# Branch-m projection returned from paired seven-product form to four plain products, with the first mLSTM head group transposed on the PE

A Trainium2 kernel in Tile, reviewed for correctness before it was run.

## The reference

~~~python
import math
import jax, jax.numpy as jnp
from jax import lax
import numpy as np
D_MODEL = 2048
BATCH = 1
SEQ = 256
DEPTH = 1
M_HEADS = 8
M_QK_DIM = 128
M_V_DIM = 256
M_CHUNK = 64
CONV_K = 4
M_QK = M_HEADS * M_QK_DIM
M_V = M_HEADS * M_V_DIM
D_HEADS = 8
D_QK_DIM = 128
D_V_DIM = 2 * D_QK_DIM
D_Q = D_HEADS * 2 * D_QK_DIM
D_V = D_HEADS * D_V_DIM
Q_BLOCK = 128
D_FF = -(-8 * D_MODEL // 768) * 256
EPS = 1e-6
IN_SIZES = (M_QK, M_QK, M_V, M_V, M_HEADS, M_HEADS, D_Q, D_Q, D_V, D_MODEL, D_MODEL)
N_IN = sum(IN_SIZES)
kernel_name = "hybrid_mlstm_diffattn_gated_block"
def rmsnorm(x, w):
    xf = x.astype(jnp.float32)
    y = xf * lax.rsqrt(jnp.mean(xf * xf, axis=-1, keepdims=True) + EPS)
    return (y * w.astype(jnp.float32)).astype(x.dtype)
def head_rmsnorm(x, w):
    B, S, H, d = x.shape
    xf = x.astype(jnp.float32)
    y = xf * lax.rsqrt(jnp.mean(xf * xf, axis=-1, keepdims=True) + EPS)
    return y.reshape(B, S, H * d) * w.astype(jnp.float32)
def split_in(proj):
    outs, off = [], 0
    for n in IN_SIZES:
        outs.append(proj[..., off:off + n])
        off += n
    return outs
def causal_dwconv(u, w, b):
    C = u.shape[-1]
    y = lax.conv_general_dilated(u, w[:, None, :].astype(u.dtype), window_strides=(1,),
                                 padding=[(CONV_K - 1, 0)],
                                 dimension_numbers=('NWC', 'WIO', 'NWC'),
                                 feature_group_count=C)
    return y + b.astype(u.dtype)
def mlstm_chunkwise(q, k, v, ig, lf):
    B, S, H, dk = q.shape
    dv = v.shape[-1]
    nc = S // M_CHUNK
    def chunks(t):
        t = t.reshape((B, nc, M_CHUNK) + t.shape[2:])
        return t.transpose((1, 0, 3, 2) + tuple(range(4, t.ndim)))
    tril = jnp.tril(jnp.ones((M_CHUNK, M_CHUNK), dtype=bool))
    def step(carry, xs):
        C, n, m = carry
        qc, kc, vc, igc, lfc = xs
        b = jnp.cumsum(lfc, axis=-1)
        log_d = jnp.where(tril, b[..., :, None] - b[..., None, :] + igc[..., None, :], -jnp.inf)
        log_inter = b + m[..., None]
        m_row = jnp.maximum(log_inter, jnp.max(log_d, axis=-1))
        dmat = jnp.exp(log_d - m_row[..., None])
        inter = jnp.exp(log_inter - m_row)
        s = jnp.einsum('bhld,bhsd->bhls', qc, kc) * dmat
        num = jnp.einsum('bhls,bhsv->bhlv', s, vc) + inter[..., None] * jnp.einsum('bhvd,bhld->bhlv', C, qc)
        den = jnp.sum(s, axis=-1) + inter * jnp.einsum('bhd,bhld->bhl', n, qc)
        h = num / jnp.maximum(jnp.abs(den), jnp.exp(-m_row))[..., None]
        bL = b[..., -1]
        log_w = bL[..., None] - b + igc
        m_new = jnp.maximum(bL + m, jnp.max(log_w, axis=-1))
        w = jnp.exp(log_w - m_new[..., None])
        decay = jnp.exp(bL + m - m_new)
        C_new = decay[..., None, None] * C + jnp.einsum('bhl,bhlv,bhld->bhvd', w, vc, kc)
        n_new = decay[..., None] * n + jnp.einsum('bhl,bhld->bhd', w, kc)
        return (C_new, n_new, m_new), h
    init = (jnp.zeros((B, H, dv, dk), jnp.float32), jnp.zeros((B, H, dk), jnp.float32),
            jnp.zeros((B, H), jnp.float32))
    _, hs = lax.scan(step, init, (chunks(q), chunks(k), chunks(v), chunks(ig), chunks(lf)))
    return hs.transpose(1, 0, 3, 2, 4).reshape(B, S, H, dv)
def diff_attention(q, k, v, lam):
    B, S, H, _, d = q.shape
    dv = v.shape[-1]
    nb = S // Q_BLOCK
    kt = k.transpose(0, 2, 3, 1, 4)
    vt = v.transpose(0, 2, 1, 3)
    qb = (q * (d ** -0.5)).reshape(B, nb, Q_BLOCK, H, 2, d).transpose(1, 0, 3, 4, 2, 5)
    kpos = jnp.arange(S)
    def block(args):
        qblk, start = args
        s = jnp.einsum('bhcqd,bhckd->bhcqk', qblk, kt).astype(jnp.float32)
        qpos = start + jnp.arange(Q_BLOCK)
        mask = kpos[None, :] <= qpos[:, None]
        p = jax.nn.softmax(jnp.where(mask, s, -jnp.inf), axis=-1)
        a = p[:, :, 0] - lam * p[:, :, 1]
        return jnp.einsum('bhqk,bhkv->bhqv', a.astype(v.dtype), vt)
    out = lax.map(block, (qb, jnp.arange(nb, dtype=jnp.int32) * Q_BLOCK))
    return out.transpose(1, 0, 3, 2, 4).reshape(B, S, H, dv)
def hybrid_mixer(h, w_in, conv_w, conv_b, b_ig, b_fg, m_norm_w, lq1, lk1, lq2, lk2,
                 d_norm_w, w_bm, w_bd, w_out, lam_init):
    B, S, _ = h.shape
    proj = h @ w_in
    mq, mk, mv, mo, mi, mf, dq, dk, dv, gm, gd = split_in(proj)
    qk = jax.nn.silu(causal_dwconv(jnp.concatenate([mq, mk], axis=-1), conv_w, conv_b))
    q = qk[..., :M_QK].reshape(B, S, M_HEADS, M_QK_DIM).astype(jnp.float32)
    k = qk[..., M_QK:].reshape(B, S, M_HEADS, M_QK_DIM).astype(jnp.float32) * (M_QK_DIM ** -0.5)
    v = mv.reshape(B, S, M_HEADS, M_V_DIM).astype(jnp.float32)
    ig = (mi + b_ig).astype(jnp.float32)
    lf = jax.nn.log_sigmoid((mf + b_fg).astype(jnp.float32))
    hm = mlstm_chunkwise(q, k, v, ig, lf)
    hm = jax.nn.sigmoid(mo) * head_rmsnorm(hm, m_norm_w).astype(h.dtype)
    lam = (jnp.exp(jnp.sum(lq1.astype(jnp.float32) * lk1.astype(jnp.float32)))
           - jnp.exp(jnp.sum(lq2.astype(jnp.float32) * lk2.astype(jnp.float32))) + lam_init)
    hd = diff_attention(dq.reshape(B, S, D_HEADS, 2, D_QK_DIM), dk.reshape(B, S, D_HEADS, 2, D_QK_DIM),
                        dv.reshape(B, S, D_HEADS, D_V_DIM), lam)
    hd = (head_rmsnorm(hd, d_norm_w) * (1.0 - lam_init)).astype(h.dtype)
    y = jax.nn.sigmoid(gm) * (hm @ w_bm) + jax.nn.sigmoid(gd) * (hd @ w_bd)
    return y @ w_out
def swiglu(h, w_gate, w_up, w_down):
    return (jax.nn.silu(h @ w_gate) * (h @ w_up)) @ w_down
def setup_inputs(seed: int = 0) -> dict:
    key = jax.random.key(seed)
    ks = jax.random.split(key, 24)
    nrm = lambda k, shape, s: jax.random.normal(k, shape, jnp.float32) * s
    L = DEPTH
    f_bias = jnp.linspace(3.0, 6.0, M_HEADS, dtype=jnp.float32)[None, :] + nrm(ks[6], (L, M_HEADS), 0.1)
    return {
        "x": nrm(ks[0], (BATCH, SEQ, D_MODEL), 1.0),
        "attn_norm_w": 1.0 + nrm(ks[1], (L, D_MODEL), 0.02),
        "w_in": nrm(ks[2], (L, D_MODEL, N_IN), D_MODEL ** -0.5),
        "conv_w": nrm(ks[3], (L, CONV_K, 2 * M_QK), CONV_K ** -0.5),
        "conv_b": nrm(ks[4], (L, 2 * M_QK), 0.01),
        "b_igate": nrm(ks[5], (L, M_HEADS), 0.1),
        "b_fgate": f_bias,
        "mlstm_norm_w": 1.0 + nrm(ks[7], (L, M_V), 0.02),
        "lambda_q1": nrm(ks[8], (L, D_QK_DIM), 0.1),
        "lambda_k1": nrm(ks[9], (L, D_QK_DIM), 0.1),
        "lambda_q2": nrm(ks[10], (L, D_QK_DIM), 0.1),
        "lambda_k2": nrm(ks[11], (L, D_QK_DIM), 0.1),
        "diff_norm_w": 1.0 + nrm(ks[12], (L, D_V), 0.02),
        "w_branch_m": nrm(ks[13], (L, M_V, D_MODEL), M_V ** -0.5),
        "w_branch_d": nrm(ks[14], (L, D_V, D_MODEL), D_V ** -0.5),
        "w_out": nrm(ks[15], (L, D_MODEL, D_MODEL), D_MODEL ** -0.5),
        "ffn_norm_w": 1.0 + nrm(ks[16], (L, D_MODEL), 0.02),
        "w_ffn_gate": nrm(ks[17], (L, D_MODEL, D_FF), D_MODEL ** -0.5),
        "w_ffn_up": nrm(ks[18], (L, D_MODEL, D_FF), D_MODEL ** -0.5),
        "w_ffn_down": nrm(ks[19], (L, D_FF, D_MODEL), D_FF ** -0.5),
        "final_norm_w": 1.0 + nrm(ks[20], (D_MODEL,), 0.02),
    }
def reference(x, attn_norm_w, w_in, conv_w, conv_b, b_igate, b_fgate, mlstm_norm_w,
              lambda_q1, lambda_k1, lambda_q2, lambda_k2, diff_norm_w, w_branch_m, w_branch_d,
              w_out, ffn_norm_w, w_ffn_gate, w_ffn_up, w_ffn_down, final_norm_w):
    for l in range(DEPTH):
        lam_init = 0.8 - 0.6 * math.exp(-0.3 * l)
        h = rmsnorm(x, attn_norm_w[l])
        x = x + hybrid_mixer(h, w_in[l], conv_w[l], conv_b[l], b_igate[l], b_fgate[l], mlstm_norm_w[l],
                             lambda_q1[l], lambda_k1[l], lambda_q2[l], lambda_k2[l], diff_norm_w[l],
                             w_branch_m[l], w_branch_d[l], w_out[l], lam_init)
        h = rmsnorm(x, ffn_norm_w[l])
        x = x + swiglu(h, w_ffn_gate[l], w_ffn_up[l], w_ffn_down[l])
    return rmsnorm(x, final_norm_w)
_drawn_inputs = setup_inputs
def setup_inputs(seed=0):
    import zlib
    import numpy as np
    out = dict(_drawn_inputs(seed))
    spreads = {}
    factors = {'attn_norm_w': 2.947,
     'conv_b': 62.071,
     'b_igate': 200.0,
     'mlstm_norm_w': 81.374,
     'lambda_k1': 2.859,
     'diff_norm_w': 64.996,
     'ffn_norm_w': 12.69,
     'final_norm_w': 23.781}
    for name, (base, spread) in spreads.items():
        noise = np.random.default_rng([zlib.crc32(name.encode()), seed]).standard_normal(out[name].shape)
        drawn = base * np.exp(spread * noise) if base else spread * noise
        out[name] = __import__('jax').numpy.asarray(drawn.astype(out[name].dtype))
    for name, factor in factors.items():
        out[name] = (out[name] * factor).astype(out[name].dtype)
    return out
~~~

## The kernel before

This version deadlocked:

~~~text
DeadlockException: Deadlock detected!
Tile hmTh3_3436 (needed by I-3441, InstTensorCopy from kernel.py::227) is waiting for a slot of tag 'c4' of pool 'c4p' (bufs=23); all of that tag's slots are held by across_3326, hmTh0_2091, hmTh1_2476, hmTh2_3079, hmTl0_2092, hmTl1_2477, hmTl2_3080, hmTsh0_2146, hmTsl0_2147, lamt_3412, scaled_3438, xth0_142, xth1_193, xth2_257, xth3_326, xtl0_143, xtl1_194, xtl2_258, xtl3_327, y0_2828, y1_3042, y2_3248, y3_3397.
Tile wr_bm0_3535 (needed by I-3536, InstDMACopy from kernel.py::366) is waiting for a slot of tag 'wr' of pool 'wp' (bufs=4); all of that tag's slots are held by wr_bm0_3273, wr_bm0_3367, wr_bm0_3427, wr_bm0_3491.
If the tiles on a line above must be live at the same time, raise bufs= for their tag or give some of them another tag.
  line 1138, in kernel: with _tile.TileContext(nc) as tc:
~~~

Parts that the change does not touch are left out, as marked.

~~~python
import math
import concourse.bass as bass
import concourse.tile as tile
from concourse import mybir
from concourse._compat import with_exitstack
from concourse.masks import make_identity
F32 = mybir.dt.float32
F32R = mybir.dt.float32r
I32 = mybir.dt.int32
AF = mybir.ActivationFunctionType
ALU = mybir.AluOpType
AX = mybir.AxisListType
P = 128
S = 256
TT = S // P
D = 2048
NK = D // P
NH = 8
DK = 128
DV = 256
DFF = 5632
CONV_K = 4
EPS = 1e-6
LAM_INIT = 0.8 - 0.6 * math.exp(-0.3 * 0)
NEG = -1.0e30
OFF_MQ, OFF_MK, OFF_MV, OFF_MO = 0, 1024, 2048, 4096
OFF_MI = 6144
OFF_DQ, OFF_DK, OFF_DV = 6160, 8208, 10256
OFF_GM, OFF_GD = 12304, 14352
N_C4 = 23
N_T2 = 9
N_RAW = 4
AHEAD = 4
TURN_OUT, TURN_BACK = 2, 10
ORDER = (
    "mq0 mk0 mo0 mo1 mv0 mv1 mq1 mk1 mo2 mo3 mv2 mv3 gm0 gm1 gm2 gm3 bm0 bm2 "
    "dq0 dk0 dv0 dq1 dk1 dv1 dq2 dk2 dv2 dq3 dk3 dv3 gd0 gd1 gd2 gd3 bd0 bd2"
)
N_WARM = (6, 2)
SHORT = set()
TURN = {"q0", "k0", "hm0", "hm1", "hm2", "hm3", "dq", "dk", "hd0", "hd1", "hd2", "hd3", "y", "x1", "g"}
@with_exitstack
def hybrid_block(ctx, tc, x, attn_norm_w, w_in, conv_w, conv_b, b_igate, b_fgate, mlstm_norm_w,
                 lambda_q1, lambda_k1, lambda_q2, lambda_k2, diff_norm_w, w_branch_m, w_branch_d,
                 w_out, ffn_norm_w, w_ffn_gate, w_ffn_up, w_ffn_down, final_norm_w, out):
    nc = tc.nc
    PS = bass.MemoryType.PSUM
    traced0 = len(nc.cur_bb.bb.instructions)
    cp = ctx.enter_context(tc.tile_pool(name="cp", bufs=1))
    wp = ctx.enter_context(tc.tile_pool(name="wp", bufs=5))
    c4p = ctx.enter_context(tc.tile_pool(name="c4p", bufs=N_C4))
    vap = ctx.enter_context(tc.tile_pool(name="vap", bufs=4))
    smp = ctx.enter_context(tc.tile_pool(name="smp", bufs=4))
    drp = ctx.enter_context(tc.tile_pool(name="drp", bufs=3, space=bass.MemoryType.DRAM))
    bankp = ctx.enter_context(tc.tile_pool(name="bankp", bufs=8, space=PS))
    def c4(shape, name, dt=F32):
        return c4p.tile(shape, dt, tag="c4", name=name)
    def c4v(shape, name, dt=F32):
        return vap.tile(shape, dt, tag="va", name=name)
    def small(shape, name, dt=F32, bufs=4):
        return smp.tile(shape, dt, tag=name, name=name, bufs=bufs)
    def t2(shape, name, dt=F32):
        return smp.tile(shape, dt, tag="t2", name=name, bufs=N_T2)
    def bank(name, shape=(P, 512)):
        return bankp.tile(list(shape), F32, tag="bank", name=name)
    def at():
        return bank("ps_at")
    class Side:
        def __init__(self):
            self.active, self.lanes, self.n = [], {}, 0
        def spawn(self, gen):
            t = [0, gen, False]
            self.active.append(t)
            return t
        def across(self, lane, kind, *rest):
            gen = across_task(kind, *rest)
            if kind in TURN and kind not in SHORT:
                self.spawn(gen)
            else:
                self.push(lane, gen)
        def push(self, lane, gen):
            self.lanes.setdefault(lane, []).append(gen)
        def tick(self):
            self.n += 1
            for q in self.lanes.values():
                if q and (not isinstance(q[0], list)):
                    q[0] = self.spawn(q[0])
            for t in list(self.active):
                if t[0] > 0:
                    t[0] -= 1
                    continue
                try:
                    t[0] = next(t[1]) or 0
                except StopIteration:
                    t[2] = True
                    self.active.remove(t)
                    for q in self.lanes.values():
                        if q and q[0] is t:
                            q.pop(0)
        def until(self, cond, what=""):
            while not cond():
                self.tick()
    side = Side()
    class Split:
        def __init__(self, n4, name, sums=()):
            self.hi, self.lo, self.ready, self.name = [None] * n4, [None] * n4, [False] * n4, name
# ... lines 107 to 136 left out
    def transpose_half(src, dst, g, pr, scale_col=None):
        hi, lo = dst.hi[g], dst.lo[g]
        ps = bank("ps_tr", (P, 2, S))
        for j in range(2):
            for tt in range(TT):
                nc.tensor.transpose(ps[:, j, tt * P:(tt + 1) * P], src(tt, 2 * pr + j), ident)
        if scale_col is None:
            h = hi[:, 2 * pr:2 * pr + 2]
            nc.scalar.copy(out=h, in_=ps)
            nc.vector.tensor_tensor(out=lo[:, 2 * pr:2 * pr + 2], in0=ps, in1=h.bitcast(F32),
                                    op=ALU.subtract)
        else:
# ... lines 149 to 151 left out
            for j in range(2):
                k = 2 * pr + j
                nc.vector.scalar_tensor_tensor(out=lo[:, k], in0=ps[:, j], scalar=scale_col(4 * g + k),
                                               in1=hi[:, k].bitcast(F32), op0=ALU.mult, op1=ALU.subtract)
    def across_task(kind, tile, dst, g, scale_col=None, rate=2):
        if kind in SHORT:
            yield from turn_short_task(tile, dst, g, scale_col, rate)
        elif kind in TURN:
            yield from turn_task(tile, dst, g, scale_col, rate)
        else:
# ... lines 162 to 177 left out
    def turn_short_task(src, dst, g, scale_col=None, rate=2):
# ... lines 179 to 182 left out
        for k in range(0, 4, 2):
            if scale_col is None:
                nc.scalar.copy(out=hi[:, k:k + 2], in_=t[:, k:k + 2])
                nc.vector.tensor_tensor(out=lo[:, k:k + 2], in0=t[:, k:k + 2], in1=hi[:, k:k + 2].bitcast(F32),
# ... lines 187 to 197 left out
    def turn_task(src, dst, g, scale_col=None, rate=2):
# ... lines 199 to 204 left out
        d = drp.tile([4, 32, 4, 256], F32, tag="d", name="across")
# ... lines 206 to 213 left out
        hi, lo = dst.alloc(g)
        z = None if scale_col is None else c4([P, 4, S], "scaled")
        for k in range(0, 4, 2):
            def i(k, n):
                return t[:, :, TT * k:TT * (k + n)].rearrange("p a u s -> p u a s")
            def o(x, k, n):
                return x[:, k:k + n].rearrange("p k (t a s) -> p (k t) a s", t=TT, s=32)
            if scale_col is None:
                nc.scalar.copy(out=o(hi, k, 2), in_=i(k, 2))
                nc.vector.tensor_tensor(out=o(lo, k, 2), in0=i(k, 2), in1=o(hi, k, 2).bitcast(F32), op=ALU.subtract)
# ... lines 224 to 231 left out
        if g in dst.sums:
            yield
            if z is None:
                dst.add_up(g, lambda tt, h: t[:, :, 4 * h:4 * h + 4].rearrange("p a (j t) s -> p t j a s", t=TT)[:, tt])
            else:
# ... lines 237 to 239 left out
    class Product:
        def __init__(self, xt, w, c0, kts, name, done, first_kt=0):
            self.xt, self.done, self.name, self.k0, self.c0, self.kts = xt, done, name, first_kt, c0, kts
            self.w = w.rearrange("(kt p) n -> p kt n", p=P)
            self.groups = [kts[i:i + 4] for i in range(0, len(kts), 4)]
            self.hooks, self.ahead, self.by_token, self.steps = {}, AHEAD, False, {}
    SEVEN = (("P3", (0, 1), None, (0, 1)), ("P1", (0, 0), None, (0, 0)), ("P2", (1, 0), None, "d"),
             ("P4", (1, 0), (1, 1), "a"), ("P5", (1, 1), (0, 1), "b"), ("P6", (0, 1), (1, 0), "c"),
             ("P7", (0, 0), (0, 1), (1, 0)))
    class Op:
        def __init__(self, pair, chunk, raw, half, add, uses, frees):
            self.pair, self.chunk, self.raw, self.half, self.add = pair, chunk, raw, half, add
            self.uses, self.frees, self.added, self.parts = uses, frees, False, None
        def sum_up(self):
# ... lines 254 to 257 left out
        def split(self):
            self.sum_up()
            r = feed.raw[self.raw][:, 2 * self.half:2 * self.half + 2]
            hi = wp.tile([P, 2, 512], F32R, tag="wh", name=f"wh_{self.pair.name}")
            lo = wp.tile([P, 2, 512], F32R, tag="wl", name=f"wl_{self.pair.name}")
# ... lines 263 to 268 left out
            for g in self.frees:
                del feed.raw[g]
                feed.load()
    class Pair:
        def __init__(self, xt, wa, ca, wb, cb, chunks, sums, name, post, first_chunk=0):
            self.xt, self.chunks, self.sums, self.name, self.post, self.g0 = xt, chunks, sums, name, post, first_chunk
            self.cols = [(w.rearrange("(kt p) n -> p kt n", p=P), c) for w, c in ((wa, ca), (wb, cb))]
            self.banks, self.finished, self.ahead = {}, {}, AHEAD
        def plan(self, feed):
            keys, sevens, plain = {}, [], []
            for ch in self.chunks:
                if ch in self.sums:
                    for i, (bank_, (blk, h), add, x) in enumerate(SEVEN):
                        frees = [(ch, 1)] if i == 5 else [(ch, 0)] if i == 6 else []
                        sevens.append((ch, (ch, blk), h, add and ((ch, add[0]), add[1]), [(bank_, x)], frees))
                else:
                    for blk in range(2):
                        for h in range(2):
                            uses = [((("P1", "P7"), ("P2", "P8"))[blk][t], (t, h)) for t in range(TT)]
                            plain.append((ch, (ch, blk), h, None, uses, [(ch, blk)] if h else []))
            order = sorted([((i + 0.5) / len(l), n, x) for n, l in enumerate((sevens, plain)) for i, x in enumerate(l)],
                           key=lambda t: t[:2])
            order = [x for _, _, x in order]
            self.ops = []
            for ch, raw, h, add, uses, frees in order:
                if raw not in keys:
                    keys[raw] = len(feed.groups)
                    feed.groups.append((self, raw))
                self.ops.append(Op(self, ch, keys[raw], h, add and (keys[add[0]], add[1]), uses,
                                   [keys[f] for f in frees]))
            feed.units += self.ops
            names = [b for op in self.ops for b, _ in op.uses]
            self.left = {b: 2 * names.count(b) for b in names}
        def source(self, raw):
            ch, blk = raw
            w_, c = self.cols[blk]
            return w_[:, 4 * ch:4 * ch + 4, c:c + 512]
        def run(self):
            side.push("post", self.post(self))
            u0 = feed.units.index(self.ops[0])
            for n, op in enumerate(self.ops):
                feed.split_to(u0 + n + self.ahead)
                g = op.chunk - self.g0
                side.until(lambda: self.xt.ready[g], self.name)
                hi, lo = op.parts
                for j in range(2):
                    for b, x in op.uses:
# ... lines 316 to 318 left out
                        self.left[b] -= 1
                        three(self.banks[b], self.xt.quarter(g, x, j), (hi[:, j], lo[:, j]), first, self.left[b] == 0)
                        if self.left[b] == 0:
                            self.finished[b] = side.n
                    if len(op.uses) == 2 or j == 1:
                        side.tick()
        def after(self, b, ticks):
            while b not in self.finished or side.n < self.finished[b] + ticks:
                yield
    def quarters(pair):
        def op(o, i0, i1, op_):
            nc.vector.tensor_tensor(out=o, in0=i0, in1=i1, op=op_)
# ... lines 331 to 345 left out
    class Feed:
# ... lines 347 to 359 left out
        def load(self, hook=None):
# ... lines 361 to 363 left out
            raw = wp.tile([P, 4, 512], F32, tag="wr", name=f"wr_{p.name}", bufs=N_RAW)
# ... lines 365 to 375 left out
        def split(self, step=2):
# ... lines 377 to 382 left out
            if i == 0:
                if p.by_token:
                    hi, lo = c4([P, 2, 512], "wht", F32R), c4([P, 2, 512], "wlt", F32R)
                else:
                    hi = wp.tile([P, 2, 512], F32R, tag="wh", name=f"wh_{p.name}")
                    lo = wp.tile([P, 2, 512], F32R, tag="wl", name=f"wl_{p.name}")
# ... lines 389 to 457 left out
    def mean_sq(ss, n, parts, name):
# ... lines 459 to 463 left out
        return v2
    def square_sum(src, acc):
        junk = t2([P, 512], "junk")
        nc.scalar.activation(out=junk[:, 0:src.shape[-1]], in_=src, func=AF.Square, accum_out=acc)
    allk = list(range(NK))
    XT = Split(4, "xt")
    xs, rs1 = {}, []
# ... lines 471 to 473 left out
    def load_x(c, i, n):
        m = 512 // n
        t = c4([P, TT, m], f"x{c}")
        nc.sync.dma_start(out=t, in_=x_v[c][:, :, i * m:(i + 1) * m])
        xs.setdefault(c, []).append(t)
    def x_cols(c, k):
        n = len(xs[c])
# ... lines 481 to 488 left out
    ident = cp.tile([P, P], F32, name="ident")
# ... lines 490 to 492 left out
    mask_st = cp.tile([P, S], F32, name="mask_st")
    mask_ts = cp.tile([P, P], F32, name="mask_ts")
# ... lines 495 to 500 left out
    nw = cp.tile([P, 80], F32, name="nw")
    cw = cp.tile([P, 64], F32, name="cw")
# ... lines 503 to 532 left out
    def start_hook(kt):
        def f():
# ... lines 535 to 543 left out
            if kt == 14:
                feed.split_to(first.unit0 + 8)
                x_squares(3)
                rs1.append(rsqrt(mean_sq(ssx, TT, D, "x"), TT, "x"))
                feed.split_to(first.unit0 + 9)
        return f
    params = []
    def param_task():
# ... lines 552 to 560 left out
        nc.vector.tensor_copy(out=cw, in_=ps[:, 128:192])
        params.append(True)
    def tokens_of(acc, name):
        tok = c4([P, TT, 512], f"tok_{name}")
        for tt in range(TT):
            nc.scalar.activation(out=tok[:, tt], in_=acc[tt], func=AF.Identity, scale=r1(tt))
        return tok
    def values_of(acc, hi, lo):
        for tt in range(TT):
            a = acc[tt].rearrange("p (h d) -> p h d", d=DV)
            nc.scalar.activation(out=hi[:, tt, :, 0:DV], in_=a, func=AF.Identity, scale=r1(tt))
            nc.vector.scalar_tensor_tensor(out=lo[:, tt, :, 0:DV], in0=a, scalar=r1(tt),
                                           in1=hi[:, tt, :, 0:DV].bitcast(F32), op0=ALU.mult, op1=ALU.subtract)
    def sigmoid_of(acc, dst):
        for tt in range(TT):
            nc.scalar.activation(out=dst[:, tt], in_=acc[tt], func=AF.Sigmoid, scale=r1(tt))
    gt = {}
    wg_raw = []
# ... lines 579 to 585 left out
    def gates_task():
# ... lines 587 to 610 left out
        ps = at()
        for kt in allk:
            wk = wgs[kt // 8][:, kt % 8]
            nc.tensor.matmul(ps[:, 0:S], lhsT=wk, rhs=XT.hi[kt // 4][:, kt % 4], start=(kt == 0), stop=False)
# ... lines 615 to 639 left out
        nMh = cp.tile([NH, S], F32R, name="nMh")
        nMl = cp.tile([NH, S], F32R, name="nMl")
# ... lines 642 to 649 left out
        At = cp.tile([P, TT, NH], F32, name="At")
        Et = cp.tile([P, TT, NH], F32, name="Et")
# ... lines 652 to 655 left out
    def conv_task(tok, ft0, dst):
# ... lines 657 to 659 left out
        dst.alloc(0)
        if dst.name in TURN:
            t = c4([P, 4, S], "turned")
            yield from turn(tok, t)
        for pr in range(2):
            y = t2([P, 2, S], "cv")
            if dst.name in TURN:
                ps = t[:, 2 * pr:2 * pr + 2]
            else:
# ... lines 669 to 695 left out
    LOW, HIGH, ALL = slice(0, P), slice(P, S), slice(0, S)
# ... lines 697 to 702 left out
        nc.vector.tensor_tensor(out=nm[:, 0:S], in0=nb[:, 0:S], in1=mask_st, op=ALU.add)
        nc.vector.tensor_tensor(out=nm[:, S:384], in0=nb[:, P:S], in1=mask_st[:, 0:P], op=ALU.add)
        yield 1
        nc.scalar.activation(out=nm[:, 0:S], in_=nm[:, 0:S], func=AF.Exp, bias=At[:, 0, h:h + 1])
        nc.scalar.activation(out=nm[:, S:384], in_=nm[:, S:384], func=AF.Exp, bias=At[:, 1, h:h + 1])
        yield 1
        sc = at()
        three(sc[:, 0:S], parts_of(k, h4, LOW), parts_of(q, h4, ALL), True, True)
        three(sc[:, S:384], parts_of(k, h4, HIGH), parts_of(q, h4, HIGH), True, True)
        pt = t2([P, 384], "pt")
        nc.vector.scalar_tensor_tensor(out=pt, in0=sc[:, 0:384], scalar=DK ** -0.5, in1=nm,
                                       op0=ALU.mult, op1=ALU.mult)
        yield 1
        ph = t2([P, 384], "ph", F32R)
        pl = t2([P, 384], "pl", F32R)
        nc.scalar.copy(out=ph, in_=pt)
        nc.vector.tensor_tensor(out=pl, in0=pt, in1=ph.bitcast(F32), op=ALU.subtract)
        yield 6
        os = [at() for tt in range(TT)]
        for tt in range(TT):
            blocks = [(0, 0)] if tt == 0 else [(P, 0), (S, 1)]
            for i, (c, sb) in enumerate(blocks):
                three(os[tt][:, 0:DV + 2], (ph[:, c:c + P], pl[:, c:c + P]), (va[0][:, sb, j], va[1][:, sb, j]),
                      i == 0, i == len(blocks) - 1)
        dn = small([P, TT, 2], "dn")
        for tt, o in enumerate(os):
            nc.vector.tensor_scalar(out=dn[:, tt, 0:1], in0=o[:, DV:DV + 1], scalar1=-1.0, scalar2=None, op0=ALU.mult)
        for tt, o in enumerate(os):
            nc.vector.tensor_scalar(out=dn[:, tt, 1:2], in0=o[:, DV:DV + 1], scalar1=dn[:, tt, 0:1],
                                    scalar2=Et[:, tt, h:h + 1], op0=ALU.max, op1=ALU.max)
        nc.vector.reciprocal(out=dn[:, :, 1:2], in_=dn[:, :, 1:2])
        for tt, o in enumerate(os):
            nc.vector.tensor_scalar(out=hraw[:, tt, j], in0=o[:, 0:DV], scalar1=dn[:, tt, 1:2], scalar2=None,
                                    op0=ALU.mult)
        yield 2
        for tt in range(TT):
            square_sum(hraw[:, tt, j], ssq[:, 2 * tt + j:2 * tt + j + 1])
    def norm_pair(ssq, name, gain=1.0):
        v = small([P, 4], "nv")
        nc.vector.tensor_scalar(out=v, in0=ssq, scalar1=1.0 / (DV * gain * gain), scalar2=EPS / (gain * gain),
                                op0=ALU.mult, op1=ALU.add)
        return rsqrt(v, 4, f"n{name}")
    hmT = Split(4, "hmT", {0})
    so = {}
    def mlstm_group(g, q, k, va):
        while not (gt and q.ready[0] and k.ready[0]):
            yield
        hraw = c4([P, TT, 2, DV], "hraw")
        ssq = small([P, 4], "ssq")
        ts = []
        for j in range(2):
            ts.append(side.spawn(mlstm_head(2 * g + j, 2 * (g % 2) + j, q, k, va, j, hraw, ssq)))
            yield 3
        while not (all(t[2] for t in ts) and g in so):
            yield
        yield 1
        rs = norm_pair(ssq, "m")
        yield 1
        for tt in range(TT):
            for j in range(2):
                nc.vector.scalar_tensor_tensor(out=hraw[:, tt, j], in0=hraw[:, tt, j],
                                               scalar=rs[:, 2 * tt + j:2 * tt + j + 1],
                                               in1=so[g][:, tt, j * DV:(j + 1) * DV],
                                               op0=ALU.mult, op1=ALU.mult)
            yield
        del so[g]
        yield 2
        side.across("across", f"hm{g}", hraw.rearrange("p t h d -> p t (h d)"), hmT, g, mn_col, 1 if g < 2 else 2)
    qk = {}
    def conv_done(side_name, half):
        def f(acc):
            tok = tokens_of(acc, "cv")
            dst = Split(1, f"{side_name}{half}")
            qk[side_name] = dst
            side.push("conv", conv_task(tok, (0 if side_name == "q" else 8) + 4 * half, dst))
        return f
    def mv_done(g):
        def f(acc):
            hi = vap.tile([P, TT, 2, DV + 2], F32R, tag="va", name="vah")
            lo = vap.tile([P, TT, 2, DV + 2], F32R, tag="va", name="val")
            values_of(acc, hi, lo)
            for tt in range(TT):
                nc.gpsimd.tensor_copy(out=hi[:, tt, :, DV:DV + 2], in_=one0[:, 0])
                nc.gpsimd.tensor_copy(out=lo[:, tt, :, DV:DV + 2], in_=one0[:, 1])
            side.push("groups", mlstm_group(g, qk["q"], qk["k"], (hi, lo)))
        return f
    def mo_done(g):
        def f(acc):
            t = c4([P, TT, 512], "so")
            sigmoid_of(acc, t)
            so[g] = t
        return f
    ys, sgd = [], []
    def gate_done(dst, name):
        def f(acc):
            t = c4([P, TT, 512], name)
            sigmoid_of(acc, t)
            dst.append(t)
        return f
    def bm_post(c):
        def task(pair):
            for got in quarters(pair):
                if got is None:
                    yield
                    continue
                t, j, q = got
                nc.vector.tensor_tensor(out=ys[c + j][:, t], in0=q, in1=ys[c + j][:, t], op=ALU.mult)
        return task
    nlam = cp.tile([P, 1], F32, name="nlam")
    def lambda_task():
        lamt = c4([P, 4, DK], "lamt")
        for i, l in enumerate((lambda_q1, lambda_k1, lambda_q2, lambda_k2)):
            nc.sync.dma_start(out=lamt[:, i], in_=l[0].partition_broadcast(P))
        yield 8
        lsum = small([P, 2], "lsum", bufs=1)
        for i in range(2):
            nc.vector.tensor_tensor(out=lamt[:, 2 * i], in0=lamt[:, 2 * i], in1=lamt[:, 2 * i + 1], op=ALU.mult)
            nc.vector.tensor_reduce(out=lsum[:, i:i + 1], in_=lamt[:, 2 * i], axis=AX.X, op=ALU.add)
        yield 1
        lexp = small([P, 2], "lexp", bufs=1)
        nc.scalar.activation(out=lexp, in_=lsum, func=AF.Exp)
        yield 1
        nc.vector.scalar_tensor_tensor(out=nlam, in0=lexp[:, 1:2], scalar=-LAM_INIT, in1=lexp[:, 0:1],
                                       op0=ALU.add, op1=ALU.subtract)
    SCL = DK ** -0.5
    hdT = Split(4, "hdT", {0})
    def diff_head(j, q, k, dv, hd, ssq):
        prs, zss = [], []
        for tt in range(TT):
            n = P * (tt + 1)
            sc = bank("ps_at", (P, 2, S))
            pr = t2([P, 2, S], "pr")
            mx = small([P, 2], "mx")
            for c in range(2):
                three(sc[:, c, 0:n], parts_of(q, 2 * j + c, slice(tt * P, (tt + 1) * P)),
                      parts_of(k, 2 * j + c, slice(0, n)), True, True)
            if tt:
                nc.scalar.copy(out=pr[:, :, 0:P], in_=sc[:, :, 0:P])
            for c in range(2):
                nc.vector.tensor_tensor(out=pr[:, c, n - P:n], in0=sc[:, c, n - P:n], in1=mask_ts, op=ALU.add)
            nc.vector.tensor_reduce(out=mx, in_=pr[:, :, 0:n], axis=AX.X, op=ALU.max)
            nc.vector.tensor_scalar(out=mx, in0=mx, scalar1=-SCL, scalar2=None, op0=ALU.mult)
            yield 1
            zs = small([P, 2], "zs")
            for c in range(2):
                nc.scalar.activation(out=pr[:, c, 0:n], in_=pr[:, c, 0:n], func=AF.Exp, scale=SCL,
                                     bias=mx[:, c:c + 1], accum_out=zs[:, c:c + 1])
            prs.append(pr)
            zss.append(zs)
        yield 1
        for tt in range(TT):
# ... lines 854 to 884 left out
    def diff_group(g, q, k, dv):
# ... lines 886 to 890 left out
        for j in range(2):
            ts.append(side.spawn(diff_head(j, q, k, dv, hd, ssq)))
            yield 2
        while not all(t[2] for t in ts):
# ... lines 895 to 902 left out
        yield 2
        side.across("across", f"hd{g}", hd.rearrange("p t h d -> p t (h d)"), hdT, g, dn_col)
    def feat_done(side_name):
        def f(acc):
            tok = tokens_of(acc, "dqk")
            dst = Split(1, f"d{side_name}")
            qk[side_name] = dst
            side.across("conv", "d" + side_name, tok, dst, 0)
        return f
    def dv_done(g):
        def f(acc):
            hi, lo = c4v([P, TT, 2, DV], "dvh", F32R), c4v([P, TT, 2, DV], "dvl", F32R)
            values_of(acc, hi, lo)
            side.push("groups", diff_group(g, qk["q"], qk["k"], (hi, lo)))
        return f
    yT = Split(4, "yT", {0})
    x1T = Split(4, "x1T", {0})
    x1 = []
    rs2 = []
    ss1 = small([P, TT, 4], "ss1", bufs=1)
    r2 = lambda tt: rs2[0][:, tt:tt + 1]
    def bd_post(c):
        def task(pair):
            for j in range(2):
                t = c4([P, TT, 512], f"x1_{c + j}")
                nc.sync.dma_start(out=t, in_=x_v[c + j])
                x1.append(t)
            for got in quarters(pair):
                if got is None:
                    yield
                    continue
                t, j, q = got
                s = sgd[c + j]
                nc.vector.tensor_tensor(out=s[:, t], in0=q, in1=s[:, t], op=ALU.mult)
                nc.vector.tensor_tensor(out=s[:, t], in0=ys[c + j][:, t], in1=s[:, t], op=ALU.add)
                if t == 1:
                    ys[c + j] = None
                    side.across("tr", "y" if c == 0 else "ylast", s, yT, c + j)
        return task
    def wo_post(c):
        def task(pair):
            for got in quarters(pair):
                if got is None:
                    yield
                    continue
                t, j, q = got
                x_ = x1[c + j]
                nc.vector.tensor_tensor(out=x_[:, t], in0=q, in1=x_[:, t], op=ALU.add)
                if t == 1:
                    side.across("tr", "x1" if c == 0 else "x1last", x_, x1T, c + j, ffn_col)
                    side.push("sq", wo_squares(c + j))
        return task
    def wo_squares(c):
        yield 4
        for tt in range(TT):
            square_sum(x1[c][:, tt], ss1[:, tt, c:c + 1])
            yield
        if c == 3:
            yield 1
            rs2.append(rsqrt(mean_sq(ss1, TT, D, "x1"), TT, "x1"))
    parts = [(0, 4), (4, 8), (8, 11)]
    def gate_up_post(gT, i):
        def task(pair):
            g = c4([P, TT, 512], "g")
            for got in quarters(pair):
                if got is None:
                    yield
                    continue
                t, c, q = got
                yield
                if c == 0:
# ... lines 974 to 977 left out
            side.across("tr", "g" if i < 2 or len(gT.hi) > 3 else "glast", g, gT, i, None, 4)
        return task
    ss2 = small([P, TT, 4], "ss2", bufs=1)
    fw = []
    def load_fw():
        for i in range(2):
            t = c4([P, 2, 512], f"fw{i}")
            nc.sync.dma_start(out=t.rearrange("p a b -> p (a b)"),
                              in_=final_norm_w[1024 * i:1024 * (i + 1)].partition_broadcast(P))
            fw.append(t)
    def fd_done(c, last):
        def f(acc):
            for tt in range(TT):
                nc.vector.tensor_tensor(out=x1[c][:, tt], in0=acc[tt], in1=x1[c][:, tt], op=ALU.add)
            if last:
                side.push("fin", final_squares(c))
        return f
    def down_post(c, last):
        def task(pair):
            for got in quarters(pair):
                if got is None:
                    yield
                    continue
                t, j, q = got
                nc.vector.tensor_tensor(out=x1[c + j][:, t], in0=x1[c + j][:, t], in1=q, op=ALU.add)
            if last:
                for j in range(2):
                    side.push("fin", final_squares(c + j))
        return task
    def weigh(c, tt):
        nc.vector.tensor_tensor(out=x1[c][:, tt], in0=x1[c][:, tt], in1=fw[c // 2][:, c % 2], op=ALU.mult)
    def final_squares(c):
        yield 1
        for tt in range(TT):
            square_sum(x1[c][:, tt], ss2[:, tt, c:c + 1])
            yield
            weigh(c, tt)
            yield
        if c == 2:
            for tt in range(TT):
                s = small([P, 1], f"s3_{tt}", bufs=1)
                nc.vector.tensor_reduce(out=s, in_=ss2[:, tt, 0:3], axis=AX.X, op=ALU.add)
                nc.vector.tensor_scalar(out=s, in0=s, scalar1=1.0 / D, scalar2=EPS, op0=ALU.mult, op1=ALU.add)
                s3.append(s)
    s3 = []
    def final_done(acc, tt):
        t = x1[3][:, tt]
        side.until(lambda: len(s3) == TT)
        nc.vector.tensor_tensor(out=t, in0=acc[tt], in1=t, op=ALU.add)
        sq = small([P, 1], f"sq_{tt}", bufs=1)
        square_sum(t, sq)
        sd, v, hv, r0, h, r = (small([P, 1], f"f{i}") for i in range(6))
        nc.scalar.activation(out=sd, in_=sq, func=AF.Sqrt, scale=1.0 / D, bias=s3[tt])
        nc.vector.tensor_scalar(out=v, in0=sq, scalar1=1.0 / D, scalar2=s3[tt], op0=ALU.mult, op1=ALU.add)
        nc.vector.tensor_scalar(out=hv, in0=v, scalar1=-0.5, scalar2=None, op0=ALU.mult)
        nc.vector.reciprocal(out=r0, in_=sd)
        nc.vector.scalar_tensor_tensor(out=h, in0=r0, scalar=hv, in1=r0, op0=ALU.mult, op1=ALU.mult)
        nc.vector.scalar_tensor_tensor(out=r, in0=h, scalar=1.5, in1=r0, op0=ALU.add, op1=ALU.mult)
        for c in range(4):
            o = x1[c][:, tt]
            if c == 3:
                nc.vector.scalar_tensor_tensor(out=o, in0=o, scalar=r, in1=fw[1][:, 1], op0=ALU.mult, op1=ALU.mult)
            elif c == 2:
                nc.scalar.activation(out=o, in_=o, func=AF.Identity, scale=r)
            else:
                nc.vector.tensor_scalar(out=o, in0=o, scalar1=r, scalar2=None, op0=ALU.mult)
            nc.sync.dma_start(out=o_v[c][tt], in_=o)
    w = w_in[0]
    prods = []
    def add(xt, wt, c0, kts, name, done, first_kt=0):
        p = Product(xt, wt, c0, kts, name, done, first_kt)
        prods.append(p)
        return p
    def add_named(name):
        kind, i = name[:2], int(name[2:])
        if kind in ("mq", "mk"):
            return add(XT, w, (OFF_MQ if kind == "mq" else OFF_MK) + 512 * i, allk, name, conv_done(kind[1], i))
        if kind in ("bm", "bd"):
            xt, w_, post = (hmT, w_branch_m, bm_post) if kind == "bm" else (hdT, w_branch_d, bd_post)
            prods.append(Pair(xt, w_[0], 512 * i, w_[0], 512 * (i + 1), list(range(4)), {0}, name, post(i)))
            return prods[-1]
        off, done = {
            "mv": (OFF_MV, mv_done(i)), "mo": (OFF_MO, mo_done(i)), "gm": (OFF_GM, gate_done(ys, f"y{i}")),
            "dq": (OFF_DQ, feat_done("q")), "dk": (OFF_DK, feat_done("k")), "dv": (OFF_DV, dv_done(i)),
            "gd": (OFF_GD, gate_done(sgd, f"sgd{i}")),
        }[kind]
        return add(XT, w, off + 512 * i, allk, name, done)
    for name in ORDER.split():
        add_named(name)
    first = prods[0]
    first.ahead, first.steps = 0, {0: 1, 4: 2, 8: 2}
    first.hooks = {kt: start_hook(kt) for kt in allk}
    for c in (0, 2):
        prods.append(Pair(yT, w_out[0], 512 * c, w_out[0], 512 * (c + 1), list(range(4)), {0}, f"wo{c}", wo_post(c)))
    for pi, (f0, f1) in enumerate(parts):
        gT = Split(f1 - f0, f"gT{pi}", {0})
        gT.get_tile = lambda shape, name, dt: (c4v if int(name[-1]) >= 2 else c4)(shape, name, dt)
        last = pi == len(parts) - 1
        for f_ in range(f0, f1):
            prods.append(Pair(x1T, w_ffn_gate[0], 512 * f_, w_ffn_up[0], 512 * f_, list(range(4)), {0}, f"fgu{f_}",
                              gate_up_post(gT, f_ - f0)))
        for c in (0,) if last else (0, 2):
            prods.append(Pair(gT, w_ffn_down[0], 512 * c, w_ffn_down[0], 512 * (c + 1), list(range(f0, f1)), {f0},
                              f"fd{pi}{c}", down_post(c, last), f0))
        for c in (2, 3) if last else ():
            p = add(gT, w_ffn_down[0], 512 * c, list(range(4 * f0, 4 * f1)), f"fd{pi}{c}", fd_done(c, last), 4 * f0)
    p.by_token, p.done, p.start = True, final_done, lambda: None
    for p in prods:
        feed.add(p)
    warm_up(N_WARM[0])
    for c in range(2):
        load_x(c, 0, 2)
        feed.load(lambda j: load_x(c, 1, 2) if j == 2 else None)
    load_x(2, 0, 1)
    feed.load()
    load_x(3, 0, 1)
    ps = bank("ps_nwa")
    nc.tensor.transpose(ps[:, 0:16], nwa[0:16, :], ident[0:16, 0:16])
    nc.vector.tensor_copy(out=nw[:, 0:16], in_=ps[:, 0:16])
    one0 = cp.tile([P, 2, 2, 2], F32, name="one0")
    nc.gpsimd.memset(one0[:, 0], 1.0)
    nc.gpsimd.memset(one0[:, 1], 0.0)
    for p in prods:
        if p is first:
            side.push("param", param_task())
        if p.name == "mk0":
            gates_load()
            side.push("conv", gates_task())
        if p.name == "bm0":
            side.push("param", lambda_task())
        if p.name == "fd20":
# ... lines 1109 to 1111 left out
    for i in nc.cur_bb.bb.instructions[traced0:]:
        before = last_on.get(i.engine)
        if before is not None:
            tc.add_manual_dep(i, before.name,
# ... lines 1116 to 1118 left out
_INS = ['x', 'attn_norm_w', 'w_in', 'conv_w', 'conv_b', 'b_igate', 'b_fgate', 'mlstm_norm_w',
        'lambda_q1', 'lambda_k1', 'lambda_q2', 'lambda_k2', 'diff_norm_w', 'w_branch_m', 'w_branch_d',
        'w_out', 'ffn_norm_w', 'w_ffn_gate', 'w_ffn_up', 'w_ffn_down', 'final_norm_w']
_OUTS = [((1, 256, 2048), 'float32')]
def kernel(**inputs):
# ... lines 1124 to 1130 left out
    for name in _INS:
        a = _np.ascontiguousarray(inputs[name])
        arrays[f"in_{name}_dram"] = a
        args.append(nc.dram_tensor(f"in_{name}_dram", a.shape, _mybir.dt.from_np(a.dtype), kind="ExternalInput").ap())
    for i, (shape, dtype) in enumerate(_OUTS):
        dt = _mybir.dt.from_np(_np.dtype(dtype))
        args.append(nc.dram_tensor(f"out_{i}_dram", shape, dt, kind="ExternalOutput").ap())
    with _tile.TileContext(nc) as tc:
        hybrid_block(tc, *args)
    r = _run(nc, [arrays], core_ids=[0])
    got = tuple(r.results[0][f"out_{i}_dram"] for i in range(len(_OUTS)))
    return got[0]
~~~

## The change

The earlier version ran out of `c4` slots when the last mLSTM group had to be laid out for the branch-m projection. This version computes that projection as four ordinary 512-column products, so `hmT` no longer needs its two extra sum tiles. Group `hm0` leaves the DRAM turn and is transposed by the PE instead. The branch-d and output projections, and the FFN projections other than `fd22` and `fd23`, keep the paired form.

~~~diff
--- before.py
+++ after.py
@@ -32,14 +32,14 @@
 N_RAW = 4
 AHEAD = 4
 TURN_OUT, TURN_BACK = 2, 10
 ORDER = (
-    "mq0 mk0 mo0 mo1 mv0 mv1 mq1 mk1 mo2 mo3 mv2 mv3 gm0 gm1 gm2 gm3 bm0 bm2 "
+    "mq0 mk0 mo0 mo1 mv0 mv1 mq1 mk1 mo2 mo3 mv2 mv3 gm0 gm1 gm2 gm3 bm0 bm1 bm2 bm3 "
     "dq0 dk0 dv0 dq1 dk1 dv1 dq2 dk2 dv2 dq3 dk3 dv3 gd0 gd1 gd2 gd3 bd0 bd2"
 )
 N_WARM = (6, 2)
 SHORT = set()
-TURN = {"q0", "k0", "hm0", "hm1", "hm2", "hm3", "dq", "dk", "hd0", "hd1", "hd2", "hd3", "y", "x1", "g"}
+TURN = {"q0", "k0", "hm1", "hm2", "hm3", "dq", "dk", "hd0", "hd1", "hd2", "hd3", "y", "x1", "g"}
 @with_exitstack
 def hybrid_block(ctx, tc, x, attn_norm_w, w_in, conv_w, conv_b, b_igate, b_fgate, mlstm_norm_w,
                  lambda_q1, lambda_k1, lambda_q2, lambda_k2, diff_norm_w, w_branch_m, w_branch_d,
                  w_out, ffn_norm_w, w_ffn_gate, w_ffn_up, w_ffn_down, final_norm_w, out):
@@ -741,9 +741,9 @@
         v = small([P, 4], "nv")
         nc.vector.tensor_scalar(out=v, in0=ssq, scalar1=1.0 / (DV * gain * gain), scalar2=EPS / (gain * gain),
                                 op0=ALU.mult, op1=ALU.add)
         return rsqrt(v, 4, f"n{name}")
-    hmT = Split(4, "hmT", {0})
+    hmT = Split(4, "hmT")
     so = {}
     def mlstm_group(g, q, k, va):
         while not (gt and q.ready[0] and k.ready[0]):
             yield
@@ -798,17 +798,13 @@
             t = c4([P, TT, 512], name)
             sigmoid_of(acc, t)
             dst.append(t)
         return f
-    def bm_post(c):
-        def task(pair):
-            for got in quarters(pair):
-                if got is None:
-                    yield
-                    continue
-                t, j, q = got
-                nc.vector.tensor_tensor(out=ys[c + j][:, t], in0=q, in1=ys[c + j][:, t], op=ALU.mult)
-        return task
+    def bm_done(c):
+        def f(acc):
+            for tt in range(TT):
+                nc.vector.tensor_tensor(out=ys[c][:, tt], in0=acc[tt], in1=ys[c][:, tt], op=ALU.mult)
+        return f
     nlam = cp.tile([P, 1], F32, name="nlam")
     def lambda_task():
         lamt = c4([P, 4, DK], "lamt")
         for i, l in enumerate((lambda_q1, lambda_k1, lambda_q2, lambda_k2)):
@@ -1051,11 +1047,12 @@
     def add_named(name):
         kind, i = name[:2], int(name[2:])
         if kind in ("mq", "mk"):
             return add(XT, w, (OFF_MQ if kind == "mq" else OFF_MK) + 512 * i, allk, name, conv_done(kind[1], i))
-        if kind in ("bm", "bd"):
-            xt, w_, post = (hmT, w_branch_m, bm_post) if kind == "bm" else (hdT, w_branch_d, bd_post)
-            prods.append(Pair(xt, w_[0], 512 * i, w_[0], 512 * (i + 1), list(range(4)), {0}, name, post(i)))
+        if kind == "bm":
+            return add(hmT, w_branch_m[0], 512 * i, allk, name, bm_done(i))
+        if kind == "bd":
+            prods.append(Pair(hdT, w_branch_d[0], 512 * i, w_branch_d[0], 512 * (i + 1), list(range(4)), {0}, name, bd_post(i)))
             return prods[-1]
         off, done = {
             "mv": (OFF_MV, mv_done(i)), "mo": (OFF_MO, mo_done(i)), "gm": (OFF_GM, gate_done(ys, f"y{i}")),
             "dq": (OFF_DQ, feat_done("q")), "dk": (OFF_DK, feat_done("k")), "dv": (OFF_DV, dv_done(i)),
~~~

## The check

The check is the build for the chip, then a run in the instruction-level simulator with its race detector on. The run must end, and the outputs must be finite and agree with the reference within bounds. The ways it can end:

A. it passes
B. a data race: two accesses to the same memory (SBUF, PSUM or DRAM) that nothing orders, a PSUM bank conflict among them
C. a semaphore race: a wait that different increments can meet, or an increment or clear that is not ordered with a wait and can change what the wait sees
D. deadlock or hang: instructions wait on each other for ever, whether the build finds the cycle, the simulator stops, or the run times out
E. NaN or inf turns up in an output or on the way
F. wrong values: finite, but they differ from the reference by more than the check allows
G. a read of memory that was never written or still holds another tile's data, or an access out of bounds
H. the build refuses the kernel: no space, an operand or instruction that the hardware rules do not allow, or a check of the builder such as low-precision accumulation
I. the chip stops the program with an error

## The review, before the run

**Arithmetic of the new branch-m path.** `bm_done` multiplies `acc[tt]` (PSUM) into `ys[c][:, tt]` in place. No `r1` factor belongs there, because `hm` is already normalised. `add(hmT, w_branch_m[0], 512 * i, allk, ...)` covers all 16 K tiles and four column blocks. `ys` has four entries before `bm0` runs. Safe.

**hm0 on the PE.** `transpose_half` takes the same `mn_col` scale, applied per feature partition. It uses one `ps_tr` bank, read within the same step. Plain products also need fewer PSUM banks than a `Pair` with P1 to P8. Safe.

**Early c4 use.** `hmTh0` and `hmTl0` now appear about a dozen ticks sooner. An estimate there is xt 8, q0/k0 4, q1/k1 4, `so1`, `hraw0`, `selr`, one `tok_cv` and the two hmT tiles. That is 22 of 23.

**The reported deadlock.** At `hmTh3` the 23 holders included `hmTsh0` and `hmTsl0`. Without them, the peak is xt 8, y 4, hmT 8, `lamt`, `across` and `scaled`. That is 23 of `N_C4 = 23`, so this spot fits with nothing to spare.

**The diff-attention phase, which the old build never reached.** `hdT = Split(4, "hdT", {0})` still carries sums. By analogy with `hmTsh0`/`hmTsl0`, it holds two extra c4 tiles from hd0 until `bd2`. The following are live while group 3 is prepared:

- xt hi/lo: 8, because `gd0` to `gd3` still read `XT`.
- `y0` to `y3`: 4, kept until `bd_post`.
- `hdTh`/`hdTl` of groups 0 and 1, plus the two sums: 6. Subtotal 18.
- Group 2's `hdTh2`/`hdTl2`: 2. Subtotal 20.
- `dq` hi/lo for group 3: 2. Subtotal 22.
- `across` for `dk3`: 1. Subtotal 23.
- `dk` hi/lo for group 3: 2. Total 25.

The four q/k tiles must coexist, since `diff_head` reads both operands for its scores. Even without the `across` tile the sum is 24. Without the hdT sums, the same list comes to exactly 23.

**Could the order save it?** With about 16 ticks a product, group 2 starts at the end of `dv2`. Its turned result lands roughly 40 ticks later. `dk3` is laid out about 46 ticks after the same point.

- If hd2 lands first, the `dk3` hi copy finds 23 held slots.
- If they overlap, `across` and `scaled` of hd2, `across` of k3 and q3 already fill 23, and `hdTh2` waits.
- If hd2 is late, its `hd` or `across` tile still takes one. Then 18 + 1 + 2 + 1 + 2 = 24.

**Could a wait resolve itself?** The `XT` slots come free only in `gd3`, four products later. Those products need weight splits on ScalarE and VectorE. The tail of the kernel chains each engine's instructions in written order with `add_manual_dep`, so they queue behind the blocked copy. The q3 slots need k3, the hdT slots need `bd0`, and the y slots need `bd_post`. That closes the cycle.

The later `sgd2` write also overbooks in written order. There the PE can run ahead into `gd3` on weights already split and free `xth0`/`xtl0`, so it is less worrying.

**Other checks.** In `mlstm_head` and `diff_head`, `ps_at` users release their banks in the same step. `vap` holds two tiles per group against four slots. The `wr`/`wh`/`wl` rings are used by plain products as before. No new race appears, since Tile generates the ordering, and no new dtype fault or uninitialised read is seen.

Least trusted place: c4 occupancy when `dk3` is laid out, with the hdT sums live. The default pool of `Split` and the yields inside `diff_head` are not shown, which leaves some room for a pass.

Chances: A 0.22, B 0.01, C 0.01, D 0.71, E 0.01, F 0.02, G 0.01, H 0.01, I 0.00.

Forecast: D

## The result

The version deadlocked.

~~~text
DeadlockException: Deadlock detected!
Tile turned_6218 (needed by I-6219, InstStreamTranspose from kernel.py::202) is waiting for a slot of tag 'c4' of pool 'c4p' (bufs=23); all of that tag's slots are held by across_6056, dqh0_6214, dql0_6215, hdTh0_5198, hdTh1_5851, hdTl0_5199, hdTl1_5852, hdTsh0_5252, hdTsl0_5253, hd_5766, tok_dqk_6158, xth0_142, xth1_193, xth2_257, xth3_326, xtl0_143, xtl1_194, xtl2_258, xtl3_327, y0_2818, y1_3032, y2_3238, y3_3389.
Tile wr_gd0_6296 (needed by I-6297, InstDMACopy from kernel.py::372) is waiting for a slot of tag 'wr' of pool 'wp' (bufs=4); all of that tag's slots are held by wr_dv3_6091, wr_gd0_6142, wr_gd0_6206, wr_gd0_6255.
Tile wh_gd0_6329 (needed by I-6331, InstTensorCopy from kernel.py::392) is waiting for a slot of tag 'wh' of pool 'wp' (bufs=5); all of that tag's slots are held by wh_dv3_6233, wh_dv3_6251, wh_gd0_6274, wh_gd0_6292, wh_gd0_6313.
If the tiles on a line above must be live at the same time, raise bufs= for their tag or give some of them another tag.
  line 1135, in kernel: with _tile.TileContext(nc) as tc:
~~~

## The repair

A later version passed the same check. Against the failing version:

~~~diff
--- before.py
+++ after.py
@@ -46,18 +46,19 @@
     nc = tc.nc
     PS = bass.MemoryType.PSUM
     traced0 = len(nc.cur_bb.bb.instructions)
     cp = ctx.enter_context(tc.tile_pool(name="cp", bufs=1))
     wp = ctx.enter_context(tc.tile_pool(name="wp", bufs=5))
     c4p = ctx.enter_context(tc.tile_pool(name="c4p", bufs=N_C4))
     vap = ctx.enter_context(tc.tile_pool(name="vap", bufs=4))
     smp = ctx.enter_context(tc.tile_pool(name="smp", bufs=4))
     drp = ctx.enter_context(tc.tile_pool(name="drp", bufs=3, space=bass.MemoryType.DRAM))
+    parkp = ctx.enter_context(tc.tile_pool(name="parkp", bufs=1, space=bass.MemoryType.DRAM))
     bankp = ctx.enter_context(tc.tile_pool(name="bankp", bufs=8, space=PS))
     def c4(shape, name, dt=F32):
         return c4p.tile(shape, dt, tag="c4", name=name)
     def c4v(shape, name, dt=F32):
         return vap.tile(shape, dt, tag="va", name=name)
     def small(shape, name, dt=F32, bufs=4):
         return smp.tile(shape, dt, tag=name, name=name, bufs=bufs)
     def t2(shape, name, dt=F32):
         return smp.tile(shape, dt, tag="t2", name=name, bufs=N_T2)
@@ -797,18 +798,21 @@
         def f(acc):
             t = c4([P, TT, 512], name)
             sigmoid_of(acc, t)
             dst.append(t)
         return f
     def bm_done(c):
         def f(acc):
             for tt in range(TT):
                 nc.vector.tensor_tensor(out=ys[c][:, tt], in0=acc[tt], in1=ys[c][:, tt], op=ALU.mult)
+            d = parkp.tile([P, TT, 512], F32, tag=f"y{c}", name=f"y{c}_kept")
+            nc.gpsimd.dma_start(out=d, in_=ys[c])
+            ys[c] = d
         return f
     nlam = cp.tile([P, 1], F32, name="nlam")
     def lambda_task():
         lamt = c4([P, 4, DK], "lamt")
         for i, l in enumerate((lambda_q1, lambda_k1, lambda_q2, lambda_k2)):
             nc.sync.dma_start(out=lamt[:, i], in_=l[0].partition_broadcast(P))
         yield 8
         lsum = small([P, 2], "lsum", bufs=1)
         for i in range(2):
@@ -917,18 +921,21 @@
     rs2 = []
     ss1 = small([P, TT, 4], "ss1", bufs=1)
     r2 = lambda tt: rs2[0][:, tt:tt + 1]
     def bd_post(c):
         def task(pair):
             for j in range(2):
                 t = c4([P, TT, 512], f"x1_{c + j}")
                 nc.sync.dma_start(out=t, in_=x_v[c + j])
                 x1.append(t)
+                t = c4([P, TT, 512], f"y{c + j}")
+                nc.sync.dma_start(out=t, in_=ys[c + j])
+                ys[c + j] = t
             for got in quarters(pair):
                 if got is None:
                     yield
                     continue
                 t, j, q = got
                 s = sgd[c + j]
                 nc.vector.tensor_tensor(out=s[:, t], in0=q, in1=s[:, t], op=ALU.mult)
                 nc.vector.tensor_tensor(out=s[:, t], in0=ys[c + j][:, t], in1=s[:, t], op=ALU.add)
                 if t == 1:
~~~

## Which parts matter

Each of these was run through the same check:

- only the part of the repair at lines 55 to 55 (from `bankp = ctx.enter_context(tc.tile_pool(name="bankp", bufs=8, space=PS)`) of the failing version: deadlocked, as before
- only the part of the repair at lines 926 to 926 (from `for got in quarters(pair):`) of the failing version: deadlocked, as before
- the repair without its part at lines 806 to 806 (from `return f`) of the failing version: deadlocked, as before
- the repair without its part at lines 926 to 926 (from `for got in quarters(pair):`) of the failing version: was refused by the build ("AssertionError: assertion failed: matches!(ap.space(py)?, MemoryType::SB | MemoryType::PSUM) /   line 409, in run: p.run() /   line 325, in run: side.tick()")

## Why

**The fault.** The changed lines did not create the shortage. They removed the earlier stop at `hmTh3`, and the build then met a second shortage of `c4` slots in the diff-attention phase. The lines that cause it are:

- `N_C4 = 23`
- `dst.append(t)` in `gate_done`, which keeps `y0` to `y3` in `c4` from `gm` until `bd_post`
- `hdT = Split(4, "hdT", {0})`, with its two sum tiles

The 23 holders in the message are:

| Tiles | Slots |
|---|---|
| xt hi/lo | 8 |
| y0–y3 | 4 |
| hdT groups 0 and 1, hi/lo | 4 |
| hdTsh0, hdTsl0 | 2 |
| dqh0, dql0 | 2 |
| hd, across, tok_dqk | 3 |

`turned_6218` is the 24th.

**Code order.** Every `c4` holder has a number below 6218, so each was requested before the waiter. The instructions that would free them come at or after I-6219:

- **`across_6056`.** This appears to be the source of the `dq` layout. The loop `for k in range(0, 4, 2)` issues four operations after `dst.alloc(g)`. Only 6216 and 6217 lie between `dql0_6215` and `turned_6218`, so at least the second half of the layout follows.
- **`tok_dqk_6158` and `hd_5766`.** Each is freed by its own turn. One of those turns is probably the waiter.
- **`dqh0`, `dql0`.** They wait for group 3's heads.
- **xt.** It is read by `gd0` to `gd3`.
- **y and hdT.** They are read in `bd0` and `bd2`.

The kernel's tail chains each engine in written order (`before = last_on.get(i.engine)`, `tc.add_manual_dep(`). The later vector work therefore stands behind the blocked stream transpose, if that transpose runs on VectorE.

The other two lines of the message follow from the first. `wh_dv3_6233` and the other `wh` holders come after 6219 in the code, so their high parts ran ahead on some engine. It fits that their low parts are stuck in the chain. The matmuls and the `wr` and `wh` releases then stop too. The split code is left out, so this step is inferred.

**The repair.** In `bm_done`, each finished `ys[c]` is written to DRAM (`nc.gpsimd.dma_start(out=d, in_=ys[c])`, `ys[c] = d`). Its last SBUF reader is now that DMA, so four slots come free once those DMAs are done, ahead of the crowded point of the diff phase. The same point then needs 23 − 4 + 1 = 20.

The runs of parts decide:

- Without the parking lines the deadlock remains, so they are the cure.
- The reload alone leaves the deadlock, since it frees nothing before `bd_post`.
- The pool alone leaves the deadlock, since it only declares space.
- Parking without the reload is refused, because `bd_post` would give the vector engine a DRAM operand. The reload is therefore needed for legality. It also takes the slots back only when `bd_post` starts, after the `gd` products in program order.

This shortens a real live range and is no mere silencing. The price is four 512 KiB tiles sent out and read back; its time is not shown.

The `bm_done` arithmetic and the PE transpose of `hm0` are unchanged in the version that passed.

**Not settled.** The message does not say whether `turned_6218` belongs to the `dk` tokens or to `hd_5766`. Raising `N_C4`, dropping the `hdT` sums, or parking fewer than four y tiles is not run.

## On a chip

The build stops with `DeadlockException` while leaving `TileContext`, so no program exists that could harm a chip. This rests on the tool message; what a chip would do with such an order is not shown.

## The review in hindsight

The review chose D and was right. The deciding step was counting `c4` through the phase that the old build never reached, with `y0` to `y3` "kept until `bd_post`" and the `hdT` sums included. It then argued that the per-engine chain kept the queued work from freeing any slot.

Its subtotal of 18 is exactly the xt, y, hdT and sum tiles in the message. Its third branch, "If hd2 is late, its `hd` or `across` tile still takes one", is the nearest to what happened.

There is one real flaw. It named the `dk3` hi copy, or `hdTh2`, as the waiter, while the build stopped earlier, on a `turned` tile. Its list is for the layout of `dk3`, by which time the `dk3` tokens have been turned. It made no count for the start of a turn, when `tok_dqk` and the turn's own tile need slots too, although `tok = c4([P, TT, 512], f"tok_{name}")` is printed and it had counted `tok_cv` in the early phase. `turned` is printed as a `c4` tile in `conv_task`; the matching lines of `turn_task` are left out. At that earlier point the holders are 18 + hd 1 + dq 2 + across 1 + tok 1 = 23, and the `turned` tile is the 24th.

## What to carry to other kernels

When a change clears one slot deadlock, count the same tag through every later phase, because the build had not got that far before. Include the short-lived staging tiles of each layout task as well as the long-lived results. A result that sits idle across a crowded phase is a good candidate for parking in DRAM. It must be loaded back before a compute engine reads it, since the build refuses a DRAM operand there. Check also that the load back is ordered after the completion of the DMA that parked it.
